# A change to a kernel

A Trainium2 kernel in raw Bass. Each change is traced through the code before it is run; then its result is given, and at the end why.

## The inputs

From the reference program:

~~~python
D_MODEL = 1024
BATCH = 1
SEQ = 512
DEPTH = 2
CHUNK = 64
Q_BLOCK = 128
HEAD_DIM = 64
A_HEADS = 4
A_V_DIM = 2 * HEAD_DIM
B_HEADS = 8
B_KV_HEADS = 2
B_GROUP = B_HEADS // B_KV_HEADS
WINDOW = 128
W_CHUNKS = WINDOW // CHUNK
BAND = (W_CHUNKS + 1) * CHUNK
C_HEADS = 8
IDX_HEADS = 4
IDX_DIM = 32
TOPK_MAX = 256
NUM_BUCKETS = 32
MAX_DISTANCE = 1024
REL_HEADS = A_HEADS + B_HEADS + C_HEADS
N_BRANCH = 3
BRANCH_WIDTH = 512
N_GROUPS = 4
EXPERTS_PER_GROUP = 4
N_EXPERTS = N_GROUPS * EXPERTS_PER_GROUP
TOP_E = 2
EXPERT_FF = 256
EPS = 1e-6
NEG = -1e30
COL_SIZES = (A_HEADS * 2 * HEAD_DIM, A_HEADS * 2 * HEAD_DIM, A_HEADS * A_V_DIM,
             B_HEADS * HEAD_DIM, B_KV_HEADS * HEAD_DIM, B_KV_HEADS * HEAD_DIM,
             C_HEADS * HEAD_DIM, HEAD_DIM, HEAD_DIM,
             IDX_HEADS * IDX_DIM, IDX_DIM, IDX_HEADS)
IN_COLS = sum(COL_SIZES)
kernel_name = 'hybrid_chunk_causal_block'
_drawn_inputs = setup_inputs
def setup_inputs(seed: int = 0) -> dict:
    key = jax.random.key(seed)
    ks = jax.random.split(key, 20)
    def nrm(k, shape, scale):
        return jax.random.normal(k, shape, jnp.float32) * scale
    return {
        'x': nrm(ks[0], (BATCH, SEQ, D_MODEL), 1.0),
        'rel_bias': nrm(ks[1], (NUM_BUCKETS, REL_HEADS), 0.5),
        'norm_mix_g': 1.0 + nrm(ks[2], (DEPTH, D_MODEL), 0.05),
        'w_in': nrm(ks[3], (DEPTH, D_MODEL, IN_COLS), D_MODEL ** -0.5),
        'qk_norm_g': 1.0 + nrm(ks[4], (DEPTH, N_BRANCH, 2, HEAD_DIM), 0.05),
        'diff_lambda': nrm(ks[5], (DEPTH, 4, HEAD_DIM), 0.1),
        'diff_subln_g': 1.0 + nrm(ks[6], (DEPTH, A_V_DIM), 0.05),
        'sinks': nrm(ks[7], (DEPTH, B_HEADS), 0.5),
        'w_branch': nrm(ks[8], (DEPTH, N_BRANCH, BRANCH_WIDTH, D_MODEL), BRANCH_WIDTH ** -0.5),
        'w_gate': nrm(ks[9], (DEPTH, D_MODEL, N_BRANCH * D_MODEL), D_MODEL ** -0.5),
        'b_gate': nrm(ks[10], (DEPTH, N_BRANCH * D_MODEL), 0.02),
        'w_out': nrm(ks[11], (DEPTH, D_MODEL, D_MODEL), D_MODEL ** -0.5),
        'norm_ffn_g': 1.0 + nrm(ks[12], (DEPTH, D_MODEL), 0.05),
        'w_router_group': nrm(ks[13], (DEPTH, D_MODEL, N_GROUPS), D_MODEL ** -0.5),
        'b_router_group': nrm(ks[14], (DEPTH, N_GROUPS), 0.01),
        'w_router_expert': nrm(ks[15], (DEPTH, D_MODEL, N_EXPERTS), D_MODEL ** -0.5),
        'b_router_expert': nrm(ks[16], (DEPTH, N_EXPERTS), 0.01),
        'w_ff_gate': nrm(ks[17], (DEPTH, N_EXPERTS, D_MODEL, EXPERT_FF), D_MODEL ** -0.5),
        'w_ff_up': nrm(ks[18], (DEPTH, N_EXPERTS, D_MODEL, EXPERT_FF), D_MODEL ** -0.5),
        'w_ff_down': nrm(ks[19], (DEPTH, N_EXPERTS, EXPERT_FF, D_MODEL), EXPERT_FF ** -0.5),
    }
def setup_inputs(seed=0):
    import zlib
    import numpy as np
    out = dict(_drawn_inputs(seed))
    spreads = {}
    factors = {'sinks': 8.0, 'b_gate': 2.763, 'b_router_group': 3.116, 'b_router_expert': 3.148}
    for name, (base, spread) in spreads.items():
        noise = np.random.default_rng([zlib.crc32(name.encode()), seed]).standard_normal(out[name].shape)
        drawn = base * np.exp(spread * noise) if base else spread * noise
        out[name] = __import__('jax').numpy.asarray(drawn.astype(out[name].dtype))
    for name, factor in factors.items():
        out[name] = (out[name] * factor).astype(out[name].dtype)
    return out
~~~

## The kernel

This version passes the check below. Parts that the changes do not touch are left out, as marked.

~~~python
import itertools
import math
from contextlib import ExitStack
import numpy as np
import concourse.bass as bass
from concourse import mybir
F32 = mybir.dt.float32
F32R = mybir.dt.float32r
I32 = mybir.dt.int32
ALU = mybir.AluOpType
ACT = mybir.ActivationFunctionType
AX = mybir.AxisListType
P = 128
D_MODEL, SEQ, DEPTH = 1024, 512, 2
CHUNK, HD = 64, 64
A_HEADS, B_HEADS, B_KV, C_HEADS = 4, 8, 2, 8
# ... lines 17 to 20 left out
N_BRANCH, WIDTH = 3, 512
N_GROUPS, PER_GROUP = 4, 4
# ... lines 23 to 28 left out
TT = SEQ // P
KT = D_MODEL // P
RAW_SLOTS = 3
UNIT_KT = 2
SPAN = 640
CAPACITY = P
# ... lines 35 to 45 left out
EXPERT_AT = [PER_GROUP * (e % N_GROUPS) + e // N_GROUPS for e in range(N_EXPERTS)]
# ... lines 47 to 52 left out
class Job:
    def __init__(self, g):
# ... lines 55 to 59 left out
        else:
# ... lines 61 to 63 left out
            first = A_HEADS + 2 * self.pair
# ... lines 65 to 123 left out
def hybrid_block(nc, x, rel_bias, norm_mix_g, w_in, qk_norm_g, diff_lambda, diff_subln_g, sinks, w_branch,
# ... lines 125 to 139 left out
    def sem(name):
        return ctx.enter_context(nc.semaphore(name))
    with ctx:
# ... lines 143 to 162 left out
        xn = mixed[:, :, :].rearrange("p (t a) n -> p t (a n)", a=2)
        chunk_rows = (ptmp[:, :, :], mixed[:, 0:TT, :])
        ytmp = sb("ytmp", [P, SEQ])
# ... lines 166 to 176 left out
        ident = sb("ident", [P, P])
# ... lines 178 to 212 left out
        pick = score[:, 464:592].rearrange("p (k t e) -> p k t e", k=2, t=TT)
        both = hT_hi[:, 4, 0:64].rearrange("p (t e) -> p t e", t=TT)
        pick_token = hT_hi[:, 4, 64:192].rearrange("p (k t e) -> p k t e", k=2, t=TT)
        best, second, latest = (score[:, n:n + 5 * TT].rearrange("p (t g) -> p t g", t=TT) for n in (592, 612, 632))
        prod = score[:, 656:784].rearrange("p (k t e) -> p k t e", k=2, t=TT)
# ... lines 218 to 225 left out
        rank = sb("rank", [P, 2, TT])
# ... lines 227 to 240 left out
        slot_weight = sb("slot_weight", [P, N_EXPERTS])
        over_weight = sb("over_weight", [P, 8])
        pick_weight = score[:, 848:976].rearrange("p (k t e) -> p k t e", k=2, t=TT)
        mix_gain = probs[:, 2:4, :].rearrange("p a n -> p (a n)")
        gather_rows = probs[:, :, :].rearrange("p (b a) n -> p b (a n)", b=2)
# ... lines 246 to 251 stand in the diff
        def down_rows(e):
            return work[:, (PIECES * e + 2) % RING].rearrange("p (k c) n -> p k (c n)", k=2)
        banks = [ctx.enter_context(nc.psum_tensor(f"bank{i}", [P, 512], F32)) for i in range(8)]
        G = banks[0:4]
        S = banks[4:6]
        T = banks[6:8]
        O = banks[7]
        turn_banks = (T[0], T[1], S[0], S[1])
        mid = nc.dram_tensor("residual_dram", (SEQ, D_MODEL), F32, kind="Internal").ap()
        rows_in = (x.rearrange("b t d -> (b t) d"), mid)
        rows_out = (mid, out.rearrange("b t d -> (b t) d"))
        toep = nc.dram_tensor("toeplitz_dram", (REL_HEADS, SPAN), F32, kind="Internal").ap()
        stair = nc.dram_tensor("staircase_dram", (REL_HEADS, P * (SPAN + 1)), F32, kind="Internal").ap()
        xn_dram = nc.dram_tensor("normed_dram", (SEQ, D_MODEL), F32, kind="Internal").ap()
        pre_i = sem("pre_i")
        pre_c = sem("pre_c")
        pre_b = sem("pre_b")
# ... lines 269 to 271 left out
        stair_in = sem("stair_in")
# ... lines 273 to 282 left out
        raw_in = [sem(f"raw_in{i}") for i in range(RAW_SLOTS)]
        split_hi = sem("split_hi")
        split_done = sem("split_done")
        unit_used = sem("unit_used")
        par_turned = sem("par_turned")
        gain_spread = sem("gain_spread")
# ... lines 289 to 294 stand in the diff
        gains_ready = sem("gains_ready")
        ss_act = sem("ss_act")
        ss_dve = sem("ss_dve")
        ms_done = sem("ms_done")
        rs_done = sem("rs_done")
        xn_done = sem("xn_done")
# ... lines 301 to 327 left out
        pair_in = [sem("pair_in0"), sem("pair_in1")]
# ... lines 329 to 347 left out
        slots_in = sem("slots_in")
        slots_counted = sem("slots_counted")
        slots_known = sem("slots_known")
        piece_in = [sem(f"piece_in{i}") for i in range(RING)]
        first_half = sem("first_half")
        gathered = [[sem(f"gathered{i}_{l}") for i in range(2)] for l in range(DEPTH)]
        et_turned = sem("et_turned")
        et_act = sem("et_act")
        et_dve = sem("et_dve")
        gu_done = sem("gu_done")
        silu_done = sem("silu_done")
        hid_done = sem("hid_done")
        hid_turned = sem("hid_turned")
        hidT_hi = sem("hidT_hi")
        hidT_done = sem("hidT_done")
        down_hi = sem("down_hi")
# ... lines 364 to 370 left out
        w_counted = sem("w_counted")
        w_known = sem("w_known")
        early_sems = [par, row_par, gain_in, gain_spread, gain_ready, hi_by_act, *raw_in, split_hi, split_done, unit_used, par_turned, pcol_ready,
                      lam_summed, lam_exped, gains_ready, ss_act, ss_dve, ms_done, rs_done, xn_done, nt_done,
                      nhi_done, nlo_done, g_done, g_free, chunk_copied, squared, reduced, cms_done, crs_done,
# ... lines 376 to 385 stand in the diff
        e_known = sem("e_known")
        e_got = [sem(f"e_got_{l}") for l in range(DEPTH)]
        e_turned = sem("e_turned")
        e_et = sem("e_et")
        e_gu = sem("e_gu")
# ... lines 391 to 407 left out
        def unit_source(unit, l):
            kind = unit[0]
            if kind == "in":
                _, c0, w = P_CHUNKS[unit[1]]
                src, u = layer_of(w_in, l)[:, :, c0:c0 + w], unit[2]
            elif kind == "gate":
                _, n, c, u = unit
                c0 = n * D_MODEL + c * 512
                src = layer_of(w_gate, l)[:, :, c0:c0 + 512]
            elif kind == "y":
                _, n, c, u = unit
                src = w_branch.rearrange("l n w d -> (l n) w d")[l * N_BRANCH + n:l * N_BRANCH + n + 1, :, c * 512:c * 512 + 512]
            else:
                _, c, u = unit
                src = layer_of(w_out, l)[:, :, c * 512:c * 512 + 512]
            src = src[:, u * UNIT_KT * P:(u + 1) * UNIT_KT * P, :]
# ... lines 424 to 432 left out
        def _(sp):
            def constants():
                for r in (0, 20):
                    sp.dma_start(part_sum[r:r + 20, :], identity[0:20, 0:20]).then_inc(pre_c, 16)
                for dst, src in ((o_rows[:, 1, 0, :], before), (eids[:, :], expert_ids), (tokens[:, :], token_ids)):
                    sp.dma_start(dst, src).then_inc(pre_c, 16)
# ... lines 439 to 442 left out
            def parameters(l):
# ... lines 444 to 459 left out
                sp.dma_start(sink_row[:, :], layer_of(sinks, l).broadcast_to([P, B_HEADS])).then_inc(row_par, 16)
                sp.dma_start(lconst[:, :], layer_of(layer_consts, l).broadcast_to([P, 2])).then_inc(row_par, 16)
                sp.dma_start(br[:, 0:4], layer_of(b_router_group, l).broadcast_to([P, 4])).then_inc(row_par, 16)
                sp.dma_start(br[:, 4:20], layer_of(b_router_expert, l).broadcast_to([P, 16])).then_inc(row_par, 16)
# ... lines 464 to 469 left out
            def bias_rows(l, gh, dst, done):
                if l == 0:
                    sp.wait_ge(stair_in, 16 * (gh + 1))
# ... lines 473 to 501 left out
            sp.dma_start(ident[:, :], identity).then_inc(pre_i, 16)
# ... lines 503 to 512 left out
            for l in range(DEPTH):
                for n in range(RAW_SLOTS, len(units)):
# ... lines 515 to 531 left out
                    if 0 <= h < REL_HEADS and l == 0:
# ... lines 533 to 536 left out
                        if h:
                            sp.wait_ge(stair_in, 16 * h)
                        sp.dma_start(steps, copies).then_inc(stair_in, 16)
                for n in range(PIECES * N_EXPERTS):
# ... lines 541 to 551 left out
                    if part < 2:
                        for half, w in enumerate((w_ff_gate, w_ff_up)):
                            src = layer_of(w, l)[:, EXPERT_AT[e], part * 512:(part + 1) * 512, :]
                            sp.dma_start(work[:, slot, :, half * FF:(half + 1) * FF],
                                         src.rearrange("a (k p) n -> p (a k) n", p=P)).then_inc(piece_in[slot], 16)
# ... lines 557 to 567 left out
                def over_weights(i):
                    e = sp.value_load(over_expert[0:1, i:i + 1], min_val=0, max_val=N_EXPERTS - 1)
                    le = l * N_EXPERTS + e
                    for part in range(PIECES):
# ... lines 572 to 579 left out
                        if part < 2:
                            for half, w in enumerate((w_ff_gate, w_ff_up)):
                                src = w.rearrange("l e d f -> (l e) d f")[bass.ds(le, 1), part * 512:(part + 1) * 512, :]
                                sp.dma_start(work[:, slot, :, half * FF:(half + 1) * FF],
                                             src.rearrange("a (k p) n -> p (a k) n", p=P)).then_inc(piece_in[slot], 16)
                        else:
                            src = w_ff_down.rearrange("l e f d -> (l e) f d")[bass.ds(le, 1)]
                            sp.dma_start(work[:, slot].rearrange("p (k c) n -> p k (c n)", k=2),
                                         src.rearrange("a (k p) n -> p (a k) n", p=P)).then_inc(piece_in[slot], 16)
                over_blocks(sp, over_weights)
                if l < DEPTH - 1:
                    sp.wait_ge(et_turned, 2 * N_EXPERTS)
# ... lines 592 to 716 left out
        def _(pe):
# ... lines 718 to 751 left out
            def router_parts(a, first, end):
# ... lines 753 to 757 left out
                for q in range(4):
                    kt = 4 * a + q
# ... lines 760 to 768 left out
            def keep_warm(n):
                for _ in range(n):
                    nc.tensor.matmul(T[0][:, :], hT_hi[:, 0, 0:P], hT_hi[:, 0, :], start=True, stop=True)
            def out_tail(first_unit):
                def unit_tile(u, t):
                    n = first_unit + u
                    pe.wait_ge(split_done, n + 1)
                    for kk in range(UNIT_KT):
                        kt = u * UNIT_KT + kk
# ... lines 778 to 795 left out
            def rows_chunk(k, first_unit, width, lhs_hi, lhs_lo, between=None, n_units=UNITS_K):
                out_banks = banks[4:8] if k == OUT_CHUNK else G
                for u in range(n_units):
# ... lines 799 to 802 left out
                    for t in range(TT):
# ... lines 804 to 807 left out
                        for kk in range(UNIT_KT):
                            kt = u * UNIT_KT + kk
# ... lines 810 to 836 left out
            def index_logits(first):
                if first == 0:
                    pe.wait_ge(t_free, T_BLOCKS["I"])
                else:
                    pe.wait_ge(relu_done, first)
# ... lines 842 to 846 left out
            def dense_step(group):
                kind, n, c, u, t, kk, first, last_of_bank, last_of_unit = group
# ... lines 849 to 857 left out
                kt = u * UNIT_KT + kk
# ... lines 859 to 941 left out
            def turn_gathered(e):
                pe.wait_ge(gathered[l][e % 2], 16 * (e // 2 + 1))
                if e >= 1:
                    pe.wait_ge(et_act, e)
                    pe.wait_ge(et_dve, e)
                for a in range(2):
                    for q in range(4):
                        dt = 4 * a + q
# ... lines 950 to 955 stand in the diff
                    pe.wait_ge(et_dve, e + 1)
                if e >= 2:
                    pe.wait_ge(hid_done, e - 1)
                for part in range(2):
                    n = PIECES * e + part
                    pe.wait_ge(piece_in[n % RING], 32 * (n // RING + 1))
                    for kk in range(4):
# ... lines 963 to 968 stand in the diff
                                                work[:, n % RING, kk, :], start=(kt == 0), stop=(kt == KT - 1))
                    last.then_inc(first_half if part == 0 else gu_done, 1)
            def turn_hidden(e):
                pe.wait_ge(hid_done, e + 1)
                if e >= 2:
                    pe.wait_ge(hidT_done, e - 1)
                for f in range(2):
                    last = nc.tensor.transpose(T[e % 2][:, f * P:(f + 1) * P],
                                               sq[:, e % 2, FF + f * P:FF + (f + 1) * P], ident[:, :])
                last.then_inc(hid_turned, 1)
            def down(e):
                pe.wait_ge(hidT_done, e + 1)
# ... lines 981 to 983 left out
                for c in range(2):
# ... lines 985 to 988 left out
                    for f in range(2):
                        part = slice(f * P, (f + 1) * P)
                        if e == N_EXPERTS - 1:
                            last = nc.tensor.matmul(G[2 + c][:, :], pT[:, e % 2, part],
# ... lines 993 to 995 left out
                        last = three(G[2 + c][:, :], hid_hi[:, e % 2, part], hid_lo[:, e % 2, part], w_hi[:, c, f, :],
# ... lines 997 to 999 left out
            for l in range(DEPTH):
# ... lines 1001 to 1010 left out
                nc.tensor.transpose(G[TT - 1][:, 0:N_ROWS], prow[:, :],
                                    ident[0:N_ROWS, 0:N_ROWS]).then_inc(par_turned, 1)
# ... lines 1013 to 1040 left out
                for t in range(TT):
                    pe.wait_ge(parts_copied, 1 + t // (TT - 1))
                    last = nc.tensor.matmul(G[2][:, 20 * t:20 * t + 20], ytmp[0:40, t * P:(t + 1) * P], part_sum[:, :],
                                            start=True, stop=True)
                last.then_inc(logits_summed, 1)
                keep_warm(18)
                pe.wait_ge(picked, 1)
                every = both[:, :, :].rearrange("p t e -> p (t e)")
                nc.tensor.matmul(S[1][:, 0:TT * N_EXPERTS], upper[:, :], every, start=True, stop=False)
                for t in range(1, TT):
                    last = nc.tensor.matmul(S[1][:, t * N_EXPERTS:TT * N_EXPERTS], ones[:, :],
                                            every[:, 0:(TT - t) * N_EXPERTS], start=False, stop=(t == TT - 1))
                last.then_inc(counted, 1)
                keep_warm(5)
                for k in range(2):
                    pe.wait_ge(onehot_ready, k + 1)
                    for t in range(TT):
# ... lines 1058 to 1066 stand in the diff
                    if e == 0:
                        pe.wait_ge(over_summed, 1)
                        nc.tensor.matmul(T[1][:, 0:N_EXPERTS], ones[:, :].bitcast(F32), tile_sum[:, :], start=True,
                                         stop=True).then_inc(over_counted, 1)
                    if e == 1:
# ... lines 1072 to 1079 left out
                    if e < N_EXPERTS - 1:
                        turn_gathered(e + 1)
# ... lines 1082 to 1096 left out
                    if e == N_EXPERTS - 1:
                        turn_gathered(e + 1)
                def over_block(i):
                    if i == 0:
                        pe.wait_ge(et_act, N_EXPERTS + 1)
                        pe.wait_ge(et_dve, N_EXPERTS + 1)
# ... lines 1103 to 1111 left out
                    for part in range(2):
                        n = PIECES * (N_EXPERTS + i) + part
                        pe.wait_ge(piece_in[n % RING], 32 * (n // RING + 1))
                        for kk in range(4):
                            kt = 4 * part + kk
# ... lines 1117 to 1139 left out
        def _(act):
# ... lines 1141 to 1150 left out
            def norm_hi(t):
                for a in range(2):
                    act.wait_ge(nt_done, 2 * t + a + 1)
                    nc.scalar.activation(hT_hi[:, 4 * a:4 * a + 4, t * P:(t + 1) * P],
                                         banks[4 + 2 * (t % 2) + a][:, :].rearrange("p (q n) -> p q n", q=4),
                                         ACT.Copy).then_inc(nhi_done, 1)
# ... lines 1157 to 1161 left out
            def turned_hi(a, t):
                act.wait_ge(nt_done, KT + 4 * a + t + 1)
                dst = (oT_hi, hT_hi)[a][:, 0:4, t * P:(t + 1) * P]
                nc.scalar.activation(dst, banks[4 + t][:, :].rearrange("p (q n) -> p q n", q=4),
                                     ACT.Copy).then_inc(nhi_done, 1)
# ... lines 1167 to 1169 left out
            def chunk_out(c):
# ... lines 1171 to 1173 left out
                for t in range(TT):
# ... lines 1175 to 1178 left out
                    if name == "Av":
                        nc.scalar.activation(av[:, t, :], ps[:, :], ACT.Copy).then_inc(g_free, 1)
                        continue
                    if name == "I":
# ... lines 1183 to 1187 left out
                        nc.scalar.activation(iw[:, t, :], ps[:, 288:292], ACT.Copy).then_inc(chunk_copied, 1)
                        w = 64
                    elif name == "Bkv":
                        nc.scalar.activation(bv[:, t, :], ps[:, 128:256], ACT.Copy)
                        nc.scalar.activation(rows[:, t, 256:384], ps[:, 0:128], ACT.Copy).then_inc(chunk_copied, 1)
                        w = 128
                    else:
                        nc.scalar.activation(rows[:, t, :], ps[:, :], ACT.Copy).then_inc(chunk_copied, 1)
# ... lines 1196 to 1209 left out
            def turned_out(c):
                name = P_CHUNKS[c][0]
                for b in range(T_BLOCKS[name]):
                    n = fills[0]
                    act.wait_ge(t_done, n + 1)
                    src = turn_banks[b][:, :]
# ... lines 1216 to 1225 left out
                    nc.scalar.activation(dst, src, ACT.Copy, scale=gain).then_inc(t_free, 1)
                    fills[0] += 1
            def index_relu(n):
# ... lines 1229 to 1232 left out
                nc.scalar.activation(probs[:, n % 4, 0:nk], S[n % 2][:, 0:nk], ACT.Relu).then_inc(relu_done, 1)
# ... lines 1234 to 1242 left out
            def copy_turned(job, m):
# ... lines 1244 to 1246 left out
                if job.turns == 1 and job.pair is not None:
                    nc.scalar.activation(pT_bufs[job.g % 2][:, 0:2, 0:job.nk],
                                         T[0][:, 0:2 * job.nk].rearrange("p (m n) -> p m n", m=2),
                                         ACT.Copy).then_inc(t_free, 1)
                    return
                nc.scalar.activation(pT_bufs[job.g % 2][:, m, 0:job.nk], T[0][:, 0:job.nk], ACT.Copy).then_inc(t_free, 1)
            def pair_hi(q, src):
                act.wait_ge(g_done, 4 * (dense_chunk("y", q // 4, 1) + 1))
                nc.scalar.activation(oT_hi[:, q % 4, :], src, ACT.Copy).then_inc(ohi_done, 1)
            def attention():
                for s in range(SLOTS):
# ... lines 1258 to 1271 left out
                    if ended and ended.pair is not None and ended.i == TT - 1:
                        act.wait_ge(pv_done, valued(ended.g))
                        if ended.pair in SPLIT_SLOT:
                            nc.scalar.activation(held[ended.pair // 4][:, ended.u, :], O[:, :],
                                                 ACT.Copy).then_inc(o_free, 1)
# ... lines 1277 to 1279 left out
                    if b is not None:
                        act.wait_ge(t_done, rows_fill[b] + 1)
                        nc.scalar.activation(oT_hi[:, b, :], T[0][:, :], ACT.Copy,
                                             scale=sub_gain[:, 0:1]).then_inc(ohi_done, 1)
                    for kind, n, c, _, t, _, _, last_of_bank, _ in groups_of(s):
                        if kind == "gate" and last_of_bank:
                            act.wait_ge(g_done, 4 * dense_chunk("gate", n, c) + t + 1)
                            if n == 2:
                                act.wait_ge(pv_done, valued(A_JOBS - 1))
                                act.wait_ge(s_done, SCORED[A_JOBS + TT * B_HEADS // 2 - 1])
                            row = ROW_BGATE + n * KT + c * 4 + t
                            nc.scalar.activation(gates[n][c * 4 + t], G[t][:, :], ACT.Tanh, scale=0.5,
                                                 bias=pcol[:, row:row + 1]).then_inc(g_free, 1)
                for dt in range(KT):
# ... lines 1294 to 1303 stand in the diff
                        last.then_inc(et_first, 1)
                if e == 0:
                    act.wait_ge(et_first, 4)
                    act.sem_inc(et_act, 1)
                else:
                    last.then_inc(et_act, 1)
            def weights_hi(e):
                n = PIECES * e + 2
                act.wait_ge(piece_in[n % RING], 16 * (n // RING + 1))
                for c in range(2):
                    if e:
                        act.wait_ge(down_done, 2 * (e - 1) + c + 1)
                    nc.scalar.activation(w_hi[:, c, :, :], down_rows(e)[:, :, c * 512:(c + 1) * 512],
                                         ACT.Copy).then_inc(down_hi, 1)
            def rows_down(e):
# ... lines 1319 to 1323 left out
                nc.scalar.activation(xn[:, e % 4, 0:512], G[2][:, :], ACT.Copy,
                                     scale=slot_weight[:, EXPERT_AT[e]:EXPERT_AT[e] + 1]).then_inc(y_act, 1)
            def table_rows():
                for a in range(2):
                    act.wait_ge(pre_mm, a + 1)
                    nc.scalar.activation(akT[0:REL_HEADS, a, 0:SPAN // 2], S[a][0:REL_HEADS, 0:SPAN // 2],
                                         ACT.Copy, scale=-1.0).then_inc(pre_row, 1)
            for l in range(DEPTH):
# ... lines 1332 to 1335 left out
                for t in range(3):
                    if t == (0 if l else 1):
                        for a in range(2):
                            act.wait_ge(gain_spread, a + 1)
                            nc.scalar.activation(mix_gain[:, a * 512:(a + 1) * 512], G[a][:, :],
                                                 ACT.Copy).then_inc(gain_ready, 1)
# ... lines 1342 to 1346 left out
                nc.scalar.activation(pcol[:, :], G[TT - 1][:, 0:N_ROWS], ACT.Copy).then_inc(pcol_ready, 1)
# ... lines 1348 to 1358 left out
                nc.scalar.activation(w_hi[:, n % 2, :, :], raw[:, n % RAW_SLOTS, :, :], ACT.Copy).then_inc(hi_by_act, 1)
# ... lines 1360 to 1373 left out
                act.dma_start(slot_id, slot_ids).then_inc(slots_in, 16)
# ... lines 1375 to 1387 left out
                for t in range(TT):
                    nc.scalar.activation(xn[:, t, :], X[:, t, :], ACT.Copy, scale=row_rs[:, 1, t:t + 1]).then_inc(xn_done, 1)
                    act.wait_ge(xn_done, 2 * TT + t + 1)
                    act.dma_start(xn_dram[t * P:(t + 1) * P, :], xn[:, t, :]).then_inc(xn_out, 16)
# ... lines 1392 to 1395 left out
                for e in range(N_EXPERTS + 1):
                    if e < N_EXPERTS:
                        act.wait_ge(gu_done, e + 1)
                        if e >= 2:
                            act.wait_ge(hid_done, e - 1)
                        nc.scalar.activation(sq[:, e % 2, 0:FF], G[e % 2][:, 0:FF], ACT.Silu).then_inc(silu_done, 1)
# ... lines 1402 to 1410 left out
                def over_act(i):
# ... lines 1412 to 1418 left out
                    nc.scalar.activation(sq[:, 0, 0:FF], G[0][:, 0:FF], ACT.Silu).then_inc(e_silu, 1)
# ... lines 1420 to 1428 left out
        def _(v):
            links = [0]
            def link(ins):
                links[0] += 1
                ins.then_inc(dve[l], 1)
                v.wait_ge(dve[l], links[0])
            def norm_scale(t):
                v.wait_ge(rs_done, t + 1)
                for a in range(2):
                    cols = slice(a * 512, (a + 1) * 512)
                    nc.vector.scalar_tensor_tensor(xn[:, t, cols], X[:, t, cols], row_rs[:, 0, t:t + 1],
                                                   mix_gain[:, cols], ALU.mult, ALU.mult).then_inc(xn_done, 1)
# ... lines 1441 to 1448 left out
            def out_rows(t, c):
                v.wait_ge(g_done, 4 * (OUT_CHUNK + c) + t + 1)
                rows = X[:, t, c * 512:(c + 1) * 512]
                src = banks[4 + t] if c == 0 else G[t]
                nc.vector.tensor_tensor(rows, src[:, :], rows, ALU.add).then_inc(g_free, 1)
# ... lines 1454 to 1459 left out
            def mix_out():
# ... lines 1461 to 1471 left out
                nc.vector.tensor_tensor_reduce(ptmp[:, 1, :], X[:, TT - 1, 512:1024], X[:, TT - 1, 512:1024], 1.0, 0.0,
                                               ALU.mult, ALU.add, row_ss[:, 2, TT - 1:TT]).then_inc(ss_dve, 1)
# ... lines 1474 to 1476 left out
                nc.vector.tensor_scalar(row_ms[:, 1, :], row_ss[:, 1, :], 1.0 / D_MODEL, EPS, ALU.mult,
                                        ALU.add).then_inc(ms_done, 1)
# ... lines 1479 to 1482 left out
            def chunk_stats(c):
# ... lines 1484 to 1486 left out
                for t in range(TT):
                    v.wait_ge(squared, n_red[0] + 1)
                    nc.vector.tensor_reduce(ss[:, t, :],
                                            sq[:, n_red[0] % 2, 0:heads * HD].rearrange("p (g d) -> p g d", d=HD),
                                            AX.X, ALU.add).then_inc(reduced, 1)
                    n_red[0] += 1
                v.wait_ge(reduced, n_red[0])
                nc.vector.tensor_scalar(head_ms[:, c % 2, 0:heads * TT], head_ss[:, c % 2, 0:heads * TT],
                                        1.0 / HD, EPS, ALU.mult, ALU.add).then_inc(cms_done, 1)
                n_cms[0] += 1
            def chunk_scale(c):
# ... lines 1498 to 1507 left out
                src = chunk_rows[c % 2]
# ... lines 1509 to 1517 left out
                first = 384 if name == "I" else 256
# ... lines 1519 to 1523 left out
            def index_score(i):
# ... lines 1525 to 1529 left out
                for h in range(IDX_HEADS):
# ... lines 1531 to 1533 left out
                    if h == 0:
                        nc.vector.tensor_scalar(dst, probs[:, n % 4, 0:nk], w, 0.0, ALU.mult,
                                                ALU.add).then_inc(relu_used, 1)
                    else:
                        nc.vector.scalar_tensor_tensor(dst, probs[:, n % 4, 0:nk], w, dst, ALU.mult,
                                                       ALU.add).then_inc(relu_used, 1)
# ... lines 1540 to 1550 left out
            def soft(job):
# ... lines 1552 to 1562 left out
                else:
                    tile_bias = [pair_bias[job.pair % 2][:, m, :] for m in range(2)]
                    if job.i == 0:
                        v.wait_ge(pair_in[job.pair % 2], 64 * (job.pair // 2 + 1))
# ... lines 1567 to 1579 left out
                first = 2 * P * (scored_together(g) and g % 2)
# ... lines 1581 to 1599 left out
            def rows_out(job):
# ... lines 1601 to 1606 left out
                if i == TT - 1:
# ... lines 1608 to 1613 left out
                    nc.vector.tensor_scalar(o_ms[:, b % 2, :], o_ss[:, b % 2, :], 1.0 / P, EPS, ALU.mult,
                                            ALU.add).then_inc(oms_done, 1)
# ... lines 1616 to 1630 left out
            def branch_out(n, c, t):
# ... lines 1632 to 1636 left out
                if n == 0:
                    nc.vector.scalar_tensor_tensor(gate, gate, 1.0, G[t][:, :], ALU.add, ALU.mult).then_inc(g_free, 1)
                    return
                link(nc.vector.scalar_tensor_tensor(G[t][:, :], gate, 1.0, G[t][:, :], ALU.add, ALU.mult))
                if n == 1:
                    nc.vector.tensor_tensor(gates[0][dt], gates[0][dt], G[t][:, :], ALU.add).then_inc(g_free, 1)
                else:
                    nc.vector.tensor_tensor(G[t][:, :], gates[0][dt], G[t][:, :], ALU.add).then_inc(y2_sum, 1)
# ... lines 1645 to 1681 left out
            def first_only(flags, values, least):
# ... lines 1683 to 1687 left out
                link(nc.vector.tensor_tensor(flags, ordered, latest.unsqueeze(3).broadcast_to([P, TT, 5, 4]),
                                             ALU.is_equal))
            def route():
                for n, rows in enumerate((slice(0, 3 * P), slice(3 * P, 4 * P))):
                    v.wait_ge(logits_done, n + 1)
                    nc.vector.tensor_copy(ytmp[0:40, rows], G[n][0:40, rows]).then_inc(parts_copied, 1)
                v.wait_ge(logits_summed, 1)
                raw_logits = G[2][:, 0:20 * TT].rearrange("p (t n) -> p t n", t=TT)
                v.wait_ge(rs_done, TT + 1)
                link(nc.vector.tensor_tensor(logit[:, :, :], raw_logits,
                                             row_rs[:, 1, :].unsqueeze(2).broadcast_to([P, TT, 20]), ALU.mult))
                link(nc.vector.tensor_tensor(logit[:, :, :], logit[:, :, :],
                                             br[:, :].unsqueeze(1).broadcast_to([P, TT, 20]), ALU.add))
# ... lines 1701 to 1703 left out
                link(nc.vector.scalar_tensor_tensor(beaten, is_best, LOWEST, sets, ALU.mult, ALU.add))
                link(nc.vector.tensor_reduce(second, beaten, AX.X, ALU.max))
                first_only(is_second, beaten, second)
                for k, chosen in enumerate((is_best, is_second)):
                    dst = pick[:, k].rearrange("p t (g e) -> p t g e", g=4)
                    last = nc.vector.tensor_tensor(dst, is_best[:, :, 0, :].unsqueeze(3).broadcast_to([P, TT, 4, 4]),
                                                   chosen[:, :, 1:5, :], ALU.mult)
                link(last)
                nc.vector.tensor_tensor(both[:, :, :], pick[:, 0], pick[:, 1], ALU.add).then_inc(picked, 1)
                nc.vector.tensor_tensor(pick_token, pick, tokens[:, :].unsqueeze(1).unsqueeze(3).broadcast_to(
                    [P, 2, TT, N_EXPERTS]), ALU.mult)
                v.wait_ge(counted, 1)
                earlier = S[1][:, 0:TT * N_EXPERTS].rearrange("p (t e) -> p t e", t=TT)
                link(nc.vector.tensor_tensor(prod, pick, earlier.unsqueeze(1).broadcast_to([P, 2, TT, N_EXPERTS]),
                                             ALU.mult))
                link(nc.vector.tensor_reduce(rank[:, :, :], prod, AX.X, ALU.add))
                v.wait_ge(slots_in, 16)
                for k in range(2):
# ... lines 1722 to 1730 stand in the diff
                link(nc.vector.tensor_tensor(four(0), logit[:, :, 0:4],
                                             best[:, :, 0].unsqueeze(2).broadcast_to([P, TT, 4]), ALU.subtract))
                link(nc.vector.memset(rt[:, 1, :], 0.0))
                for n, values in ((14, best), (15, second)):
                    link(nc.vector.tensor_tensor(four(9), is_best[:, :, 0, :], values[:, :, 1:5], ALU.mult))
                    link(nc.vector.tensor_reduce(one(n), four(9), AX.X, ALU.add))
                nc.vector.tensor_tensor(rt[:, 1, 0:TT], one(15), one(14), ALU.subtract).then_inc(rexp_in, 1)
                link(nc.vector.tensor_tensor(prod, pick, eids[:, :].unsqueeze(1).unsqueeze(1).broadcast_to(
                    [P, 2, TT, N_EXPERTS]), ALU.mult))
                link(nc.vector.tensor_reduce(eid[:, :, :], prod, AX.X, ALU.add))
                nc.vector.tensor_reduce(tile_sum[:, :], both[:, :, :].bitcast(F32).rearrange("p t e -> p e t"),
                                        AX.X, ALU.add).then_inc(over_summed, 1)
            def route_over():
                one = lambda n: rt[:, n, 0:TT]
                v.wait_ge(over_counted, 1)
                for m in range(MORE):
                    ids = slice(m * N_EXPERTS, (m + 1) * N_EXPERTS)
                    last = nc.vector.scalar_tensor_tensor(over_ids[:, ids], T[1][:, 0:N_EXPERTS],
                                                          (m + 1) * CAPACITY + 0.5, block_ids[:, ids],
# ... lines 1750 to 1756 left out
                link(nc.vector.scalar_tensor_tensor(more, from_zero, N_EXPERTS - 0.5, past, ALU.is_gt, ALU.add))
                link(nc.vector.scalar_tensor_tensor(expert, more, -float(N_EXPERTS), from_zero, ALU.mult, ALU.add))
                nc.vector.tensor_copy(over_expert[:, :], expert).then_inc(over_known, 1)
                v.wait_ge(rexp_out, 1)
                link(nc.vector.tensor_reduce(one(10), rt[:, 0, :].rearrange("p (t g) -> p t g", g=4), AX.X, ALU.add))
                link(nc.vector.tensor_scalar(one(11), rt[:, 1, 0:TT], 1.0, None, ALU.add))
# ... lines 1763 to 1806 left out
            def et_out(e):
                v.wait_ge(et_turned, 2 * e + 2)
                if e >= 2:
                    v.wait_ge(gu_done, e - 1)
# ... lines 1811 to 1813 left out
                last.then_inc(et_dve, 1)
            def experts():
                et_out(0)
                route_rest()
                for e in range(N_EXPERTS + 1):
# ... lines 1819 to 1821 left out
                    if e < N_EXPERTS:
                        v.wait_ge(silu_done, e + 1)
                        if e >= 2:
                            v.wait_ge(hid_turned, e - 1)
                        nc.vector.tensor_tensor(sq[:, e % 2, FF:2 * FF], sq[:, e % 2, 0:FF], G[e % 2][:, FF:2 * FF],
                                                ALU.mult).then_inc(hid_done, 1)
# ... lines 1828 to 1837 left out
                    if e == N_EXPERTS - 1:
                        v.wait_ge(hid_turned, e + 1)
                        nc.vector.tensor_copy(pT[:, e % 2, 0:FF], T[e % 2][:, 0:FF]).then_inc(hidT_done, 1)
                        et_out(e + 1)
                    elif e < N_EXPERTS:
                        v.wait_ge(hid_turned, e + 1)
                        if e >= 2:
                            v.wait_ge(down_done, 2 * (e - 1))
                        nc.vector.tensor_copy(hid_hi[:, e % 2, :], T[e % 2][:, 0:FF]).then_inc(hidT_hi, 1)
                        v.wait_ge(hidT_hi, e + 1)
                        nc.vector.tensor_tensor(hid_lo[:, e % 2, :], T[e % 2][:, 0:FF],
                                                hid_hi[:, e % 2, :].bitcast(F32), ALU.subtract).then_inc(hidT_done, 1)
# ... lines 1850 to 1855 left out
                    if e == 4:
                        v.wait_ge(e_counted, 1)
                        nc.vector.tensor_copy(over_weight[:, :], T[1][:, 392:400])
                        nc.vector.tensor_scalar(over_slot[:, :], T[1][:, 384:392], float(SEQ), None,
                                                ALU.add).then_inc(e_known, 1)
# ... lines 1861 to 1999 left out
~~~

## The check

Each version is built for the chip and then run in the instruction-level simulator with its race detector on. The run must end, and the outputs must be finite and agree with the reference within bounds. A version can fail by a data race, a semaphore race, a deadlock, NaN or inf, wrong values, a read of memory that it has not written, or a refusal by the build. The simulator fills memory that was never written with NaN and refuses most reads of bytes that still belong to an earlier tile.

## Change 1, to the kernel above

~~~diff
--- before.py
+++ after.py
@@ -246,6 +246,7 @@
         et = ptmp[:, :, :].rearrange("p (b a) n -> p b (a n)", b=2)
         slot_id = o_rows[:, 0, 0, :]
         over_onehot = raw[:, 0].rearrange("p a (t s) -> p a t s", s=CAPACITY)
+        first_onehot = ytmp[:, :].rearrange("p (t s) -> p t s", s=CAPACITY)
         slot_onehot = hT_hi[:, 5:7, :].rearrange("p a (t s) -> p a t s", s=CAPACITY)
         block_at = {1: 0, 2: 2 * P, 3: 5 * P}
         hid_hi, hid_lo = (hT_lo[:, n, :].rearrange("p (b f) -> p b f", b=2) for n in (4, 5))
@@ -289,6 +290,8 @@
         gain_ready = sem("gain_ready")
         hi_by_act = sem("hi_by_act")
         et_first = sem("et_first")
+        first_hot = sem("first_hot")
+        first_turned = sem("first_turned")
         pcol_ready = sem("pcol_ready")
         lam_summed = sem("lam_summed")
         lam_exped = sem("lam_exped")
@@ -376,10 +379,10 @@
                       chunk_normed, t_done, t_free, idx_done, relu_done, relu_used, s_done, soft_done, exp_done,
                       p_ready, pv_done, o_free, oms_done, ors_done, o_scaled, ohi_done, *bias_in, x_back, wrhi_done,
                       wr_split, logits_done, parts_copied, logits_summed, xn_out, picked, counted, onehot_ready,
-                      slots_in, slots_counted, slots_known, stair_in, *pair_in,
+                      slots_in, slots_counted, slots_known, first_hot, stair_in, *pair_in,
                       pair_set, y2_sum, y2_hi]
         late_sems = [rexp_in, rexp_out, over_summed, over_counted, over_known, *piece_in, first_half,
-                     et_first, et_turned, et_act, et_dve, gu_done, silu_done, hid_done, hid_turned, hidT_hi, hidT_done, down_hi,
+                     et_first, first_turned, et_turned, et_act, et_dve, gu_done, silu_done, hid_done, hid_turned, hidT_hi, hidT_done, down_hi,
                      down_lo, down_done, y_act, y_dve, x_stored, w_ready, w_counted, w_known]
         e_hot = sem("e_hot")
         e_counted = sem("e_counted")
@@ -950,6 +953,20 @@
                         last = nc.tensor.transpose(S[a][:, q * P:(q + 1) * P],
                                                    gather_rows[:, e % 2, dt * P:(dt + 1) * P], ident[:, :])
                     last.then_inc(et_turned, 1)
+            def rows_of_first():
+                pe.wait_ge(xn_done, 3 * TT)
+                pe.wait_ge(first_hot, 1)
+                for q in range(4):
+                    for t in range(TT):
+                        last = nc.tensor.matmul(S[0][:, q * P:(q + 1) * P], xn[:, t, q * P:(q + 1) * P],
+                                                first_onehot[:, t, :], start=(t == 0), stop=(t == TT - 1))
+                    last.then_inc(first_turned if q < 3 else et_turned, 1)
+            def turn_rest_of_first():
+                pe.wait_ge(gathered[l][0], 16)
+                for q in range(4):
+                    last = nc.tensor.transpose(S[1][:, q * P:(q + 1) * P],
+                                               gather_rows[:, 0, (4 + q) * P:(5 + q) * P], ident[:, :])
+                last.then_inc(et_turned, 1)
             def gate_up(e):
                 if e:
                     pe.wait_ge(et_act, e + 1)
@@ -963,6 +980,8 @@
                         kt = 4 * part + kk
                         if e == 0 and part == 0:
                             pe.wait_ge(et_first, kk + 1)
+                        if e == 0 and kt == 2:
+                            turn_rest_of_first()
                         if e == 0 and kt == 4:
                             pe.wait_ge(et_dve, 1)
                         last = nc.tensor.matmul(G[e % 2][:, :], et[:, e % 2, kt * P:(kt + 1) * P],
@@ -1058,9 +1077,9 @@
                         last = nc.tensor.matmul(S[0][:, 0:N_EXPERTS], slot_onehot[:, k, t, :], pick_token[:, k, t, :],
                                                 start=(k + t == 0), stop=(k == 1 and t == TT - 1))
                 last.then_inc(slots_counted, 1)
-                keep_warm(16)
+                keep_warm(4)
                 pe.wait_ge(slots_known, 1)
-                turn_gathered(0)
+                rows_of_first()
                 for e in range(N_EXPERTS + 1):
                     if e < N_EXPERTS:
                         gate_up(e)
@@ -1294,10 +1313,13 @@
                     act.wait_ge(y2_sum, dt + 1)
                     nc.scalar.activation(hT_hi[:, dt, :], G[dt % 4][:, :], ACT.Copy, scale=0.5).then_inc(y2_hi, 1)
             def et_out(e):
-                act.wait_ge(et_turned, 2 * e + 1)
+                if e:
+                    act.wait_ge(et_turned, 2 * e + 1)
                 if e >= 2:
                     act.wait_ge(gu_done, e - 1)
                 for q in range(4):
+                    if e == 0:
+                        act.wait_ge(first_turned if q < 3 else et_turned, q + 1 if q < 3 else 1)
                     last = nc.scalar.activation(et[:, e % 2, q * P:(q + 1) * P], S[0][:, q * P:(q + 1) * P], ACT.Copy,
                                                 scale=pcol[:, ROW_FFN + q:ROW_FFN + q + 1])
                     if e == 0:
@@ -1722,9 +1744,16 @@
                     nc.vector.tensor_tensor(slot_onehot[:, k], slot_id.unsqueeze(1).broadcast_to([P, TT, CAPACITY]),
                                             rank[:, k].unsqueeze(2).broadcast_to([P, TT, CAPACITY]),
                                             ALU.is_equal).then_inc(onehot_ready, 1)
+                chosen, place = prod[:, :, :, 0], prod[:, 0, :, 1]
+                first = EXPERT_AT[0]
+                link(nc.vector.scalar_tensor_tensor(chosen, rank[:, :, :], 1.0, pick[:, :, :, first], ALU.add, ALU.mult))
+                link(nc.vector.scalar_tensor_tensor(place, chosen[:, 0], -1.0, chosen[:, 1], ALU.add, ALU.add))
                 v.wait_ge(slots_counted, 1)
                 nc.vector.tensor_scalar(slot_token[:, :], S[0][:, 0:N_EXPERTS], float(SEQ), None,
                                         ALU.add).then_inc(slots_known, 1)
+                nc.vector.tensor_tensor(first_onehot, slot_id.unsqueeze(1).broadcast_to([P, TT, CAPACITY]),
+                                        place.unsqueeze(2).broadcast_to([P, TT, CAPACITY]),
+                                        ALU.is_equal).then_inc(first_hot, 1)
             def route_rest():
                 four = lambda n: rt[:, n, :].rearrange("p (t g) -> p t g", g=4)
                 one = lambda n: rt[:, n, 0:TT]
~~~

### Trace

1. Hunks in order.
 - `first_onehot` is a new [P, 4, 128] view of `ytmp`.
 - Semaphores `first_hot` and `first_turned` are created; `first_hot` joins the early list, `first_turned` the late one.
 - `rows_of_first` (PE) multiplies `xn` by `first_onehot` into S[0]; `turn_rest_of_first` transposes `gather_rows[:, 0, 512:1024]` into S[1].
 - `gate_up` calls the second at e = 0, kt = 2.
 - `keep_warm(16)` becomes 4, and `turn_gathered(0)` becomes `rows_of_first()`.
 - ACT's `et_out(0)` waits per quarter instead of for the whole bank.
 - `route` gains three DVE operations, on `prod[..., 0]`, `prod[:, 0, :, 1]` and `ytmp`, plus a constant `first`.

2. Does `ytmp` still have a reader when `first_onehot` is written? Its earlier contents are the logit parts in partitions 0 to 39, read by the PE matmuls that end in `last.then_inc(logits_summed, 1)`. DVE passed `v.wait_ge(logits_summed, 1)` long before. The new write covers all 128 partitions and 4·128 = 512 columns, so the PE never meets unwritten partitions 40 to 127. The PE reads after `pe.wait_ge(first_hot, 1)`. Any other use of `ytmp` in left-out lines is not visible.

3. Is the one-hot right? `EXPERT_AT[0]` = 4·0 + 0 = 0, so `first` = 0. `chosen` = (rank + 1)·pick column 0, for each k. `place` = chosen0 − 1 + chosen1. A token with expert 0 as best, rank 5, gives 6 − 1 + 0 = 5. As second it gives 0 − 1 + 6 = 5. One that did not choose it gives −1, which matches no slot id in the 0-based comparison that `slot_onehot` makes with `rank`. A rank of 128 or more matches none either. The values agree with the existing slots.

4. Are the DVE dependencies held? `rank` was written under `link`, and both new small operations are under `link`, which waits on `dve[l]`. So `first_onehot` reads a finished `place`. `prod`'s previous contents were consumed by the linked reduction into `rank`, and `pick` is at columns 464 to 591, disjoint from `prod` at 656 to 783. The later `prod` write in `route_rest` comes after `et_out(0)`, which waits for `et_turned` = 2. That follows the PE's use of `first_hot`, so `place` has been read by then.

5. Does `xn` hold the right rows? Per layer `xn_done` reaches 8 in `norm_scale` (two each for four t), and ACT's copies `xn[:, t, :]` = X·row_rs raise it to 12. `pe.wait_ge(xn_done, 3 * TT)` asks for 12. These are the rows also stored to `xn_dram`, before the FFN gain, which `et_out` still applies through `pcol[:, ROW_FFN + q...]`. The later overwrite `xn[:, e % 4, 0:512]` by `rows_down(0)` reads G[2], filled by PE matmuls issued after `rows_of_first`. The Trainium skill's TensorE page says matmuls complete in program order, so that write is behind the reads.

6. Orientation: stationary `xn[:, t, q*P:(q+1)*P]` has K = 128 tokens, M = 128 model columns; moving `first_onehot[:, t, :]` has N = 128 slots. Output is model column by slot, the transposed form that `turn_gathered` left in S[0] for q = 0 to 3. Empty slots get zero. The four groups share the bank but run one after another, each with its own start, so clearing the bits costs nothing in the finished quarters.

7. Semaphore counts. `first_turned` goes 1, 2, 3 for q = 0, 1, 2, and q = 3 raises `et_turned` to 1. ACT waits `first_turned` ≥ 1, 2, 3, then `et_turned` ≥ 1. `turn_rest_of_first` raises `et_turned` to 2, which DVE's `2 * e + 2` needs. `turn_gathered(1)` later reaches 4, consistent with the old counts; the last block is unchanged too.

8. Could it hang? PE at kt = 0 waits `et_first` ≥ 1, which ACT can supply after q = 0. At kt = 2 it waits `et_first` 3, then `gathered[l][0]`, which hangs on the gather and not on `gate_up`. At kt = 4 it waits `et_dve` 1, which follows `et_turned` 2, already issued at kt = 2. The transposes go to S[1] while the group in G[0] is open, in another bank. No cycle appears.

9. Is S[0] free when `rows_of_first` starts? The last reader is DVE's `slot_token` from `S[0][:, 0:N_EXPERTS]`, incrementing `slots_known`; `pe.wait_ge(slots_known, 1)` remains ahead. S[1] was read for `earlier` before `onehot_ready`, so that transpose target is free as well.

10. Who touches S[0] while the four quarters are being made? At the end of q = 0 the last matmul raises `first_turned` to 1. PE then goes straight to q = 1, writing `S[0][:, 128:256]` for four matmuls, with no wait between quarters. ACT passes `act.wait_ge(first_turned, 1)` and runs `nc.scalar.activation(et[:, 0, 0:128], S[0][:, 0:128], ...)`. The columns are disjoint, but the bank and all four quadrants are the same. The Trainium skill's PSUM page says a TensorE write and a ScalarE read of one bank and quadrant at the same time raise `PSUM_COLLISION`, disjoint columns included, and that guarding must go by bank. After `first_turned` = 1 nothing holds PE back until `gate_up`'s `et_first` wait, by which time all 16 matmuls have been issued.

11. Could something else keep the pair apart? The same holds for q = 1 against the writes of q = 2, and q = 2 against q = 3; only q = 3's read follows all writes to the bank. A busy ACT could arrive late and miss the overlap, but that is timing and not an order. The replaced form waited `act.wait_ge(et_turned, 2 * e + 1)`, after all four transposes of S[0], so no such pair existed; for e ≥ 1 it still does not.

12. Semaphore clearing of the early list is in left-out lines. `first_hot` is waited on right after `slots_known`, itself in that list. No printed line shows a clear between them.

13. Weighing: data, shapes, counts and values close. The open fault is the unordered sharing of bank S[0] between PE writes of quarters 1 to 3 and ACT reads of quarters 0 to 2. Nothing orders them, and a detector that treats PSUM by bank should report it in the first layer. The doubt is whether disjoint columns of one bank count as a conflict in the check. The forecast is a PSUM bank conflict.

Verdict before the run: it fails with a data race (chance of passing: 30 in 100).

### Result

The version failed with a data race.

~~~text
PsumBankConflict: PSUM bank conflict (core 0): Activation READ(bank4) and the earlier PE WRITE(bank4) both use PSUM bank 4, partitions 0-31, and nothing orders them: the earlier instruction is PE instruction #2445 and engine Activation is only synchronized with PE instructions through #2436.
Prior Instruction I-6088 :  PE Matmult out=[dt.float32@bank4_set+384:[[512, 128], [1, 128]]] in=[dt.float32@ytmp_set:[[512, 128], [1, 128]], dt.float32@mixed_set+384:[[4096, 128], [1, 128]]] start_tensor_calc=True stop_tensor_calc=False tile_size=(128, 128) tile_position=(0, 0) 
Current Instruction I-11875 : ACT Activation wait:S[first_turned]>=1 out=[dt.float32@ptmp_set:[[2048, 128], [1, 128]]] in=[dt.float32@bank4_set:[[512, 128], [1, 128]], 0, dt.float32@pcol_set+8:[[47, 128], [1, 1]], 0] func=ActivationFunctionType.Copy  update:S[et_first]++1
~~~

## Trying a fix

Steps 10 and 11 found this fault. Bank 4 is S[0]: ACT instruction I-11875, released by first_turned >= 1, reads its quarter 0 while PE I-6088, in the quarter at offset 384, is unordered with it. Each of the four quarters needs its own bank; S[1] must hold a quarter read before turn_rest_of_first, hence q = 2.

~~~diff
--- before.py
+++ after.py
@@ -259,4 +259,5 @@
         O = banks[7]
         turn_banks = (T[0], T[1], S[0], S[1])
+        first_banks = (T[0], T[1], S[1], S[0])
         mid = nc.dram_tensor("residual_dram", (SEQ, D_MODEL), F32, kind="Internal").ap()
         rows_in = (x.rearrange("b t d -> (b t) d"), mid)
@@ -959,5 +960,5 @@
                 for q in range(4):
                     for t in range(TT):
-                        last = nc.tensor.matmul(S[0][:, q * P:(q + 1) * P], xn[:, t, q * P:(q + 1) * P],
+                        last = nc.tensor.matmul(first_banks[q][:, q * P:(q + 1) * P], xn[:, t, q * P:(q + 1) * P],
                                                 first_onehot[:, t, :], start=(t == 0), stop=(t == TT - 1))
                     last.then_inc(first_turned if q < 3 else et_turned, 1)
@@ -1321,5 +1322,6 @@
                     if e == 0:
                         act.wait_ge(first_turned if q < 3 else et_turned, q + 1 if q < 3 else 1)
-                    last = nc.scalar.activation(et[:, e % 2, q * P:(q + 1) * P], S[0][:, q * P:(q + 1) * P], ACT.Copy,
+                    src = S[0] if e else first_banks[q]
+                    last = nc.scalar.activation(et[:, e % 2, q * P:(q + 1) * P], src[:, q * P:(q + 1) * P], ACT.Copy,
                                                 scale=pcol[:, ROW_FFN + q:ROW_FFN + q + 1])
                     if e == 0:
~~~

PE fills another bank whenever ACT reads a finished quarter. S[1] is reused only after et_first reaches 3, so q = 2 has been read; T[0], T[1] and S[0] are reused after gate_up(0), which waits for et_first 4. Semaphore counts stay. The new risk is an earlier reader of T[1] in left-out lines; the router matmuls likely order it before these writes. A fault hidden behind the first, in ytmp or the semaphore clears, is also possible. Chance of passing: 80 in 100.

The patched version passed the check.

The run confirms the cure in the simulator; the patched version was not run on a chip. The first block's product from `xn` and the overlap with ACT per quarter both remain, and no wait was added. S[1] could equally hold q = 0 or q = 1, and the bank per quarter is needed only as long as no wait separates the quarters. The order of earlier readers of T[1] was a guess at left-out lines. It drew no report.

## Why change 1 failed

The deciding rule is from the Trainium skill's PSUM page: guard PSUM by bank × quadrant, not by address. Before the change, `act.wait_ge(et_turned, 2 * e + 1)` held ACT until all four transposes of S[0] were done. On a chip, not run, the page says such an overlap raises `PSUM_COLLISION` and can give wrong read data, so harm is possible when timing overlaps.

The trace in hindsight. The forecast was right, and step 10 decided it; step 11 extends it to the reads of quarters 1 and 2. One detail of step 10 is off: `gate_up` waits on `piece_in` before its `et_first` wait, but that wait also comes after all 16 matmuls, so the conclusion stands. The result settles step 13's doubt: disjoint columns of one bank do count in this check. Recounted: 16 matmuls, `xn_done` 8 + 4 = 12, and `et_turned` 1, 2, then 4 all hold. Steps 2 and 12 rest partly on left-out lines, as they say; step 3's 0-based slots rest on the left-out constants `upper` and `slot_ids`. The patched version passed with these parts unchanged. The message does not print the layer that step 13 expected.

To carry over. When a wait on a whole PSUM bank is split into per-part signals, check whether one engine still accesses other columns of that bank, in the same 32-partition quadrants, while another engine uses the finished part. Disjoint columns do not separate two engines; a different bank, a different quadrant or a wait between the accesses does.
